# A change to a kernel

A Trainium2 kernel in raw Bass. Each change is traced through the code before it is run; then its result is given, and at the end why.

## The inputs

From the reference program:

~~~python
D_MODEL = 1024
BATCH = 1
SEQ = 512
DEPTH = 1
SB_HEADS = 8
SB_HEAD_DIM = 64
SB_WIDTH = SB_HEADS * SB_HEAD_DIM
SB_BLOCK = 128
GLA_HEADS = 4
GLA_DK = 64
GLA_DV = 128
GLA_KW = GLA_HEADS * GLA_DK
GLA_VW = GLA_HEADS * GLA_DV
GLA_RANK = 16
GLA_TAU = 16.0
GLA_CHUNK = 64
D_FF = 2816
CONV_WIDTH = 3
EPS = 1e-6
IN_SIZES = (SB_WIDTH, SB_WIDTH, SB_WIDTH,
            GLA_KW, GLA_KW, GLA_VW, GLA_VW,
            GLA_RANK,
            D_MODEL, D_MODEL)
IN_TOTAL = sum(IN_SIZES)
DEPTH_2 = 2
N_MIXERS = 2
N_A_LAYERS = (DEPTH_2 + 1) // 2
N_B_LAYERS = DEPTH_2 // 2
CHUNK = 128
GATE_WIDTH = D_MODEL
GATE_GROUPS = 8
GATE_GROUP_DIM = GATE_WIDTH // GATE_GROUPS
WINDOW_DILATIONS = ((128, 1), (512, 4), (2048, 16))
N_DIL_GROUPS = len(WINDOW_DILATIONS)
ATT_HEADS = 8
HEAD_DIM = 64
ATT_WIDTH = ATT_HEADS * HEAD_DIM
N_BUCKETS = 32
MAX_EXACT = N_BUCKETS // 2
REL_MAX_DISTANCE = max(w for w, _ in WINDOW_DILATIONS)
D_FF_2 = 4 * D_MODEL
NEG_INF = -1e30
def setup_inputs(seed=0):
    out = dict(first_inputs(seed))
    for name, value in second_inputs(seed + 1).items():
        if name != "x":
            out[name + "_2"] = value
    return out
def setup_inputs(seed=0):
    import zlib
    import numpy as np
    out = dict(_drawn_inputs(seed))
    spreads = {}
    factors = {'b_gate': 8.0,
     'b_alpha': 2.968,
     'gla_norm_g': 6.777,
     'norm_ffn_g': 3.176,
     'conv_b': 8.0,
     'a_ln_g_2': 2.889,
     'a_ln_b_2': 7.053}
    for name, (base, spread) in spreads.items():
        noise = np.random.default_rng([zlib.crc32(name.encode()), seed]).standard_normal(out[name].shape)
        drawn = base * np.exp(spread * noise) if base else spread * noise
        out[name] = __import__('jax').numpy.asarray(drawn.astype(out[name].dtype))
    for name, factor in factors.items():
        out[name] = (out[name] * factor).astype(out[name].dtype)
    return out
~~~

## The kernel

This version passes the check below. Parts that the changes do not touch are left out, as marked.

~~~python
import math
from contextlib import ExitStack
import numpy as np
import concourse.bass as bass
from concourse import mybir
F32 = mybir.dt.float32
F32R = mybir.dt.float32r
ALU = mybir.AluOpType
ACT = mybir.ActivationFunctionType
AX = mybir.AxisListType.X
P = 128
T = 512
D = 1024
KD = D // P
# ... lines 15 to 147 left out
        self.eng, self.sem, self.n, self.i, self.step = eng, sem, 0, None, 0
# ... lines 149 to 159 left out
def build(nc, wst, gaw, xT, prm, cst, wup, wsT, bs, rb, onehot, fdram, out):
    es = ExitStack()
    with es:
        def sb(name, shape, dt=F32, st=es):
            return st.enter_context(nc.sbuf_tensor(name, shape, dt))
        def sem(name):
            return es.enter_context(nc.semaphore(name))
# ... lines 167 to 174 left out
        ident, ones = con[:, 0, :], con[:, 1, :]
        onesr = sb("onesr", [P, P], F32R)
# ... lines 177 to 179 left out
        with ExitStack() as m1:
            ssr = sb("ssr", [P, 2, T], F32R, m1)
        sq = sb("sq", [P, 2, T])
        rtmp = sb("rtmp", [P, T])
        ssum = sb("ssum", [P, T])
# ... lines 185 to 187 left out
        def bank(b, n=1):
            return PS[:, b * T:(b + n) * T]
# ... lines 190 to 278 left out
                return sqk[:, 2 * k, :], sqk[:, 2 * k + 1, :]
            return osr[:, 2 * (k - 2), :], osr[:, 2 * (k - 2) + 1, :]
        def stick(x):
            return stk[:, x, :]
        def keep(x):
            return stk[:, 3 + x, :]
        def stick_and_keep(x, c):
            return stk[:, x:x + 4:3, c]
        def weights_pair(x):
            return (sw[:, 2, :], sw[:, 5, :]) if x == 0 else (sw[:, 3, :], sw[:, 4, :])
        def turned_bank(p, x):
            return bank(5, 3) if x and p < 3 else bank(2, 3)
        def products_bank(p, x):
            return bank((2, 3)[x] if p < 3 else (7, 2)[x])
        def bias_of(p):
            return (bias_a if p < 2 else bias_b)[:, 2 * (p % 2):2 * (p % 2) + 2, :]
        def part_bank(m):
            return bank(PART_BANKS.get(m, (A0["dilout"] + m) % 2))
        def up_bank(m):
            return bank(UP_BANKS.get(m, (A0["up10"] + m) % 2))
        def half_cols(half):
            return slice(half * T // 2, (half + 1) * T // 2)
        def half_bank(half):
            return bank((A0["down11"] + KD - 1 + half) % 2)[:, 0:T // 2]
        def half_tiles(half):
            return range(half * NT // 2, (half + 1) * NT // 2)
        def mixed_halves(g):
            return bank(2 + 2 * (g % 2), 2).rearrange("p (t h c) -> p t h c", h=2, c=P)
        def out_pair(j):
            return orr[j][:, 0, :], orr[j][:, 1, :]
        def step_bank(n):
            return bank(4 + n % 2).rearrange("p (x c) -> p x c", x=2)
        def logit_half(n):
            return bank(2, 2).rearrange("p (x h c) -> p x h c", x=2, h=2)[:, :, n % 2, :]
        def bank_logits_done(n):
            return n + 1 if n >= PAIRED else n - n % 2 + 2
        def sum_halves():
            both = bank(6)[:, 0:2 * P].rearrange("p (x h d) -> p x h d", x=2, h=2)
            return both[:, :, 0, :], both[:, :, 1, :]
        def step_out(n):
            p, part, t = step_of(n)
            o = oA[:, t, p, 0:DEN] if part else oB[:, 3 - t, p, 0:DEN]
            return o.rearrange("p (x d) -> p x d", x=2)
        def first_col(n):
            return P if step_of(n)[1:] == (1, 0) else 0
        def weigh(eng, p, parts):
            return [eng.tensor_tensor(o, o, cAB[:, k, :, p, :].unsqueeze(3).to_broadcast([P, NT, 2, DH]), ALU.mult)
                    for k, o in ((k, tile[:, :, p, 0:DEN].rearrange("p t (x d) -> p t x d", d=DH)) for k, tile in parts)]
        def hl(tile, k):
            return tile[:, 0, k, :], tile[:, 1, k, :]
        s_raw = [sem("raw0_loaded"), sem("raw1_loaded")]
        s_hi = sem("unit_hi_done")
        s_split = sem("unit_split_done")
        s_unit = sem("unit_multiplied")
        s_par = sem("params_loaded")
        s_h0 = [sem(f"h{m}_loaded") for m in range(KD)]
        s_gld = sem("decay_weights_loaded")
        s_gaz = sem("decay_weights_zeroed")
        s_gah = sem("decay_weights_hi_done")
        s_gas = sem("decay_weights_split")
        s_gam = sem("decay_rows_multiplied")
        s_fld = [sem("unit0_first_half_loaded"), sem("unit1_first_half_loaded")]
        s_fhi = sem("first_half_hi_done")
        s_fsp = sem("first_half_split")
        s_pin = sem("decay_inputs_loaded")
        s_con = sem("constants_made")
        s_wz = sem("warm_up_zeroed")
        s_cst = sem("constants_loaded")
        s_free = sem("acc_bank_free")
        s_xhi = sem("x_hi_done")
        s_x = sem("x_split_done")
        s_sqd = sem("square_done")
        s_ss = sem("square_summed")
        s_ssp = sem("square_sums_split")
        s_nmm = sem("mean_square_multiplied")
        s_nsq = sem("rms_done")
        s_rb = sem("inverse_rms_done")
        s_rbb = sem("inverse_rms_spread")
        s_r = sem("operand_split_done")
        s_dch = sem("vector_chain")
# ... lines 359 to 364 stand in the diff
        s_goc = sem("gla_outputs_half_copied")
        s_gdn = sem("gla_outputs_normed")
        s_yad = sem("branches_added")
        s_lnd = sem("v_normalized")
        s_srs = sem("sb_restarts_made")
        s_gpe = sem("gla_multiplied")
        s_gdv = sem("gla_vector_done")
        s_gac = sem("gla_scalar_done")
        s_gpo = sem("gla_masked")
        s_sqk = sem("sb_qk_split")
        s_spe = sem("sb_multiplied")
        s_svs = sem("sb_values_split")
        s_sbk = sem("sb_stick_and_keep_done")
        s_sgs = sem("sb_gate_sigmoid_done")
        s_spo = sem("sb_masked")
        s_swt = sem("sb_weights_done")
        s_swh = sem("sb_weights_hi_done")
        s_swl = sem("sb_weights_split")
        s_swp = sem("sb_output_halves_swapped")
        s_sob = sem("sb_output_copied")
        s_sig = sem("gate_sigmoid_done")
        s_cv = sem("conv_done")
        s_ge = sem("gelu_done")
        s_gns = sem("gain_products_done")
        s_gnc = sem("gain_roots_done")
        s_cts = sem("token_sums_multiplied")
        s_ctr = sem("token_rms_done")
        s_ctk = sem("token_inverse_rms_done")
        s_csp = sem("token_inverse_rms_spread")
        s_h2 = sem("first_block_normed")
        s_cac = sem("v_gelu_done")
        s_agg = sem("v_statistics_done")
        s_lns = sem("v_deviation_done")
        s_vhi = sem("v_hi_done")
        s_wsm = sem("position_sums_multiplied")
        s_bs2 = sem("position_bias_done")
        s_wsr = sem("position_weights_split")
        s_grw = sem("spatial_gate_rows_done")
        s_uhi = sem("gated_hi_done")
        s_spa = sem("positions_mixed")
        s_sgv = sem("positions_evicted")
        s_gu = sem("u_gelu_done")
        s_cpo = sem("position_weights_masked")
        s_cld = sem("position_inputs_loaded")
        s_ms = sem("relu_squared")
        s_dld = sem("bias_inputs_loaded")
        s_fst = sem("bias_rows_stored")
        s_bld = sem("bias_loaded")
        s_bhi = sem("bias_weights_split")
        s_boh = sem("bias_one_hot_rounded")
        s_bmm = sem("bias_rows_multiplied")
        s_bdv = sem("bias_rows_copied")
        s_dqk = sem("dilated_qk_split")
        s_dtv = sem("dilated_v_transposed")
        s_dvs = sem("dilated_v_split")
        s_dlo = sem("dilated_logits_multiplied")
        s_dof = sem("dilated_outputs_copied")
        s_min = sem("dilated_maxima_compared")
        s_mex = sem("merge_factors_done")
        s_fac = sem("first_merge_factors_ready")
        s_pmr = sem("first_pairs_merged")
        s_mrg = sem("dilated_merged")
        s_dop = sem("dilated_projection_part")
        s_otr = sem("dilated_outputs_transposed")
        s_dtr = sem("dilated_transposed")
        s_dpv = sem("dilated_values_multiplied")
        s_dad = sem("dilated_bias_added")
        s_dlg = sem("dilated_logits_done")
        s_dco = sem("dilated_outputs_half_copied")
        s_dac = sem("dilated_exp_done")
        s_dhi = sem("dilated_probs_hi_done")
        s_dsp = sem("dilated_probs_split")
        s_perm = sem("dilated_rows_permuted")
        s_out = sem("out_stored")
        s_fin = sem("out_ready")
        s_half = sem("last_half_multiplied")
        block = es.enter_context(nc.Block())
        def gla_out(x):
            return bank((5, 2)[x], 2).rearrange("p (t h c) -> p t h c", h=2, c=P)
        def sbank(x, n):
# ... lines 445 to 456 left out
        def _(sp):
# ... lines 458 to 467 left out
            sp.dma_start(con[:, :, :], cst[:, 0:2 * P].rearrange("p (a b) -> p a b", a=2)).then_inc(s_cst, 16)
# ... lines 469 to 484 left out
        def _(pe):
# ... lines 486 to 492 left out
            def x_tile(k):
                return xhi[:, k, :], xlo[:, k, :]
            def dense(u, a, groups, xs, i=None, us=0, as_=0, tick=None, banks=(0, 1), free=False):
                flat = [(g, t) for g, ts in enumerate(groups) for t in ts]
                for n, (g, (j, t, k)) in enumerate(flat):
                    if n == 0 or flat[n - 1][1][0] != j:
                        unit_ready(u + j, i, us)
                    first = n == 0 or flat[n - 1][0] != g
                    end = n + 1 == len(flat) or flat[n + 1][0] != g
                    if first and not free:
                        acc_wait(a + g - (len(banks) - 2), i, as_)
                    ins = mm3(pe, bank(banks[(a + g) % len(banks)]), w_tile((u + j) % SLOTS, t), xs(k), first, end)
                    if n + 1 == len(flat) or flat[n + 1][1][0] != j:
                        ins.then_inc(s_unit, 1)
                    if tick and n % 2:
                        tick(n // 2)
            def full(n_units):
                return [[(j, k, k) for k in range(UT)] for j in range(n_units)]
            def fresh(xs, made, count):
                def tile(k):
                    pe.wait_ge(made, count + k + 1)
                    return xs(k)
                return tile
            def two_units(u, a, xs, early, own=None):
                for ks in (range(early), range(early, UT)):
                    for j in range(2):
                        if ks[0] == 0:
                            unit_ready(u + j)
                            if own is None:
                                acc_wait(a + j)
                        for k in ks:
                            ins = mm3(pe, bank(own[j] if own else (a + j) % 2), w_tile((u + j) % SLOTS, k), xs(k), k == 0, k == UT - 1)
                        if ks[-1] == UT - 1:
                            ins.then_inc(s_unit, 1)
            def loop(name, turns, nu, groups, xs, made, count, before=None, done=0, early=0, own=None):
                u, a, g = U0[name], A0[name], len(groups)
                assert nu % SLOTS == 0 and g % 2 == 0 and done % g == 0
                if done:
                    pass
                elif early:
                    two_units(u, a, fresh(xs, made, count), early, own)
                    if own:
                        pe.wait_ge(s_free, a)
                    dense(u, a + 2, groups[2:], xs, free=own is not None)
                else:
                    dense(u, a, groups[:1], fresh(xs, made, count))
                    if before:
                        norm(before)
                        dense(u, a + 1, groups[1:2], xs)
                        dense(u, a + 2, groups[2:3], xs, banks=(THIRD_BANK,) * 2, free=True)
                        dense(u, a + 3, groups[3:], xs)
                    else:
                        dense(u, a + 1, groups[1:], xs)
                with pe.Fori(max(1, done // g), turns, 1) as i:
                    dense(u, a, groups, xs, i, nu, g)
            def over_partitions(o, hi_, lo_):
                pe.matmul(o, onesr[:, :], hi_, start=True, stop=False)
                return pe.matmul(o, onesr[:, :], lo_, start=False, stop=True)
            def norm(name):
                pe.wait_ge(s_ssp, N0[name])
                over_partitions(bank(7), ssr[:, 0, :], ssr[:, 1, :]).then_inc(s_nmm, 1)
            pe.wait_ge(s_wz, 1)
            for _ in range(WARM):
                pe.matmul(bank(7), sq[:, 0, 0:P], sq[:, 0, :], start=True, stop=True)
            for j, k in START_PRODUCTS:
                if j == "ga":
                    if k == 0:
                        pe.wait_ge(s_gas, 1)
                    pe.wait_ge(s_xhi, k + 1)
                    pe.matmul(bank(GA_BANK), ga_weights(k), xhi[:, k, :], start=k == 0, stop=False)
                    pe.wait_ge(s_x, k + 1)
                    ins = pe.matmul(bank(GA_BANK), ga_weights(k), xlo[:, k, :], start=False, stop=k == KD - 1)
                    if k == KD - 1:
                        ins.then_inc(s_gam, 1)
                else:
                    if k == 0:
                        pe.wait_ge(s_fsp, j + 1)
                    if k == KD // 2:
                        unit_ready(j)
                    ins = mm3(pe, bank(START_BANKS.get(j, A0["gla"])), w_tile(j, k), x_tile(k), k == 0, k == KD - 1)
# ... lines 573 to 581 stand in the diff
                if p:
                    pe.wait_ge(s_gdv, 4)
                else:
                    pe.wait_ge(s_free, A0["ga"] + 1)
                pe.matmul(bank(7), wu[:, p * P:(p + 1) * P], ga[:, :], start=True, stop=True).then_inc(s_gdm, 1)
            def turn(p):
                pe.wait_ge(s_free, A0["gla"] + GLA_UNITS.index(("vb", p)) + 1)
                pe.wait_ge(s_gdc, 3 * p + 3)
                if p:
                    pe.wait_ge(s_gdv, 8)
                    pe.wait_ge(s_gac, 2)
                for n, src in enumerate((gt[:, 7, :], gf[:, 2, :], gf[:, 3, :])):
                    for t in range(NT):
                        ins = pe.transpose(bank(2 + n)[:, t * P:(t + 1) * P], src[:, t * P:(t + 1) * P], ident)
                    ins.then_inc(s_gpe, 1)
                for t in range(NT):
                    c = slice(t * P, (t + 1) * P)
                    mm3_heads(pe, [(bank(5 + x)[:, c], (gqk[r, 2, c], gqk[r, 3, c]), (gqk[r, 0, c], gqk[r, 1, c]))
                                   for x, r in enumerate(HEAD_ROWS)], t == 0, (s_gpe,) if t == NT - 1 else ())
            def states(p):
                pe.wait_ge(s_gdv, 8 * p + 3)
                for x in range(2):
                    for n in range(7):
                        r = slice(64 * (n % 2), 64 * (n % 2) + 64)
                        c = slice((n // 2) * P, (n // 2 + 1) * P)
                        ins = mm3(pe, sbank(x, n),
                                  (gtok[r, 0, c], gtok[r, 1, c]), (gtok[r, 2 + 2 * x, c], gtok[r, 3 + 2 * x, c]),
                                  n < 2, True, skip_group_check=True)
                    ins.then_inc(s_gpe, 1)
            def outputs(p, q):
                if q < 2:
                    pe.wait_ge(s_gdv, 8 * p + 5 + q)
                    for t in range(NT):
                        c = slice(t * P, (t + 1) * P)
                        both = gla_out(q)[:, t, :, :]
                        pe.matmul(both, gtok[:, 2 + 2 * q, c], gatr[:, 2 * q:2 * q + 2, c], start=t % 2 == 0, stop=False,
                                  skip_group_check=True)
                        pe.matmul(both[:, 0, :], gtok[:, 3 + 2 * q, c], gatr[:, 2 * q, c], start=False, stop=True, skip_group_check=True)
                for n in range(1, 8) if q == 3 else ():
                    c = slice(n * GCH, (n + 1) * GCH)
                    half = slice((n % 2) * GCH, (n % 2 + 1) * GCH)
                    for x, r in enumerate(HEAD_ROWS):
                        pe.matmul(gla_out(x)[:, n // 2, :, half], gstr[r, 0, n, :], gqk[r, 0:2, c], start=False, stop=False,
                                  skip_group_check=True)
                    for x, r in enumerate(HEAD_ROWS):
                        ins = pe.matmul(gla_out(x)[:, n // 2, 0, half], gstr[r, 1, n, :], gqk[r, 0, c], start=False, stop=True,
                                        skip_group_check=True)
                        if n == 7:
                            ins.then_inc(s_gpe, 1)
            def norms(p):
                for x in range(2):
                    pe.wait_ge(s_gdv, 8 * p + 7 + x)
                    over_partitions(bank(5 + x), gatr[:, 2 * x, :], gatr[:, 2 * x + 1, :]).then_inc(s_gpe, 1)
            before = None
            for what, p in GLA_PLAN:
                if (what, p) in GLA_UNITS:
                    n = GLA_UNITS.index((what, p))
                    tick = None
                    if before == "outputs":
                        tick = lambda q: outputs(p_before, q)
                    if n in START_BANKS and n > 1:
                        dense(U0["gla"] + n, A0["gla"] + n, full(1), x_tile, banks=(START_BANKS[n],) * 2, free=True,
                              tick=lambda q: start_norm() if q == 0 else None)
                    elif n in BEHIND_START:
                        if BEHIND_START[n]:
                            pe.wait_ge(s_free, BEHIND_START[n])
                        dense(U0["gla"] + n, A0["gla"] + n, full(1), x_tile, free=True,
                              tick=lambda q: decay(0) if n == 3 and q == 0 else None)
                    elif n > 1:
                        dense(U0["gla"] + n, A0["gla"] + n, full(1), x_tile, tick=tick)
                elif what == "decay":
                    if p:
                        decay(p)
                elif what == "turn":
                    turn(p)
                elif what == "states":
                    states(p)
                elif what == "norms":
                    norms(p)
                before, p_before = what, p
# ... lines 662 to 743 left out
            def token_sums():
                pe.wait_ge(s_ss, S0["ffout"] + 2 * KD)
                for n, src in enumerate((ssum2, ssum)):
                    for t in range(NT):
                        ins = pe.matmul(bank(7)[:, NT * n + t:NT * n + t + 1], src[:, t * P:(t + 1) * P], ones[:, 0:1],
# ... lines 749 to 794 left out
            for n in range(2):
                ins = over_partitions(bank(4 + n), wsr[:, 0, 4 * n:4 * n + 4, :], wsr[:, 1, 4 * n:4 * n + 4, :])
# ... lines 797 to 821 left out
            def last_sums(half):
                tiles = half_tiles(half)
                for part, (made, count, src) in enumerate(((s_ss, S0["down11"] + KD - 1, ssum),
                                                           (s_sqd, S0["down11"] + KD + half, sq[:, (KD - 1) % 2, :]))):
                    pe.wait_ge(made, count)
                    for t in tiles:
                        ins = pe.matmul(bank(7)[:, t:t + 1], src[:, t * P:(t + 1) * P], ones[:, 0:1], start=part == 0 and t == tiles[0],
                                        stop=part == 1, skip_group_check=True)
                ins.then_inc(s_nmm, 1)
# ... lines 831 to 1002 left out
        def _(act):
# ... lines 1004 to 1012 left out
            def x_hi(m, xn, g, sn, i=None, s=0, mi=None):
                hm = h[:, m, :]
                if sn >= 2:
                    act.wait_ge(s_ss, at(sn - 1, i, s))
# ... lines 1017 to 1022 left out
            def rms(name):
                act.wait_ge(s_nmm, N0[name] + 1)
# ... lines 1025 to 1059 left out
            act.wait_ge(s_gam, 1)
# ... lines 1061 to 1150 left out
            with act.Fori(0, 2, 1) as i:
                for m in range(4):
# ... lines 1153 to 1156 left out
                    act.wait_ge(s_ss, at(sn, i, 8))
# ... lines 1158 to 1209 left out
            def mlp(layer, g):
                for half in range(2):
# ... lines 1212 to 1236 left out
                    else:
# ... lines 1238 to 1246 left out
                        def last_rms(half):
                            t = half_tiles(half)
                            act.wait_ge(s_nmm, N0["down11"] + 1 + half)
                            act.activation(rtok[:, t[0]:t[-1] + 1], bank(7)[:, t[0]:t[-1] + 1], ACT.Sqrt, bias=eps[:, 0:1],
                                           scale=1.0 / D).then_inc(s_nsq, 1)
                        act.wait_ge(s_ss, S0[dn] + KD - 2)
# ... lines 1253 to 1297 left out
                attend(tick)
            for m in range(KD):
                if m == 1:
                    hi(U0["dilout"] + 3)
                act.wait_ge(s_free, A0["dilout"] + 4 + m + 1)
                x_hi(m, None, G_MLP2 + 1, S0["dilout"] + m)
            hi(U0["up10"])
            hi(U0["up10"] + 1)
            rms("dilout")
            mlp(1, None)
        @block.vector
        def _(dve):
            chain = Chain(dve, s_dch)
            def lo(u, i=None, s=0):
                n = u + LOOK
                if n >= NU:
                    return
                dve.wait_ge(s_hi, at(n + 1, i, s))
                dve.tensor_tensor(wlo[:, n % SLOTS, :], raw[:, n % 2, :], whi[:, n % SLOTS, :].bitcast(F32),
                                  ALU.subtract).then_inc(s_split, 1)
            def x_lo(m, xn, g, i=None, s=0, mi=None):
                dve.wait_ge(s_xhi, at(xn + 1, i, s))
                gain = par[:, 8 * g + m:8 * g + m + 1] if mi is None else par[:, bass.ds(mi + 8 * g, 1)]
                dve.scalar_tensor_tensor(xlo[:, m, :], h[:, m, :], gain, xhi[:, m, :].bitcast(F32), ALU.mult,
                                         ALU.subtract).then_inc(s_x, 1)
            def sums_split(name):
                dve.wait_ge(s_ss, S0[name] + KD)
                split(ssr[:, 0, :], ssr[:, 1, :], ssum[:, :], s_ssp)
            def inverse_rms(name):
                dve.wait_ge(s_nsq, N0[name] + 1)
                dve.reciprocal(rbc[:, :], rtmp[:, :]).then_inc(s_rb, 1)
                dve.wait_ge(s_rb, N0[name] + 1)
            def split(hi_, lo_, src, sem_=None):
                chain(dve.tensor_copy(hi_, src))
                ins = dve.tensor_tensor(lo_, src, hi_.bitcast(F32), ALU.subtract)
                if sem_ is None:
                    chain(ins)
                else:
                    ins.then_inc(sem_, 1)
            def residual(name, turns, nu, ng, g, own=None):
                u, a = U0[name], A0[name]
                step = nu // ng
                def group(m, b, i=None):
                    for j in range(m * step, (m + 1) * step):
                        lo(u + j, i, nu)
                    dve.wait_ge(s_unit, at(u + (m + 1) * step, i, nu))
                    hm = h[:, at(m, i, ng), :]
                    dve.tensor_tensor(hm, hm, bank(b), ALU.add).then_inc(s_free, 1)
                    if g is not None:
                        x_lo(m if i is None else i * ng + m, X0[name] + m, g, i, ng, None if i is None else i * ng + m)
                if own:
                    for m in range(ng):
                        group(m, own[m] if m < len(own) else (a + m) % 2)
                with dve.Fori(1 if own else 0, turns, 1) as i:
                    for m in range(ng):
                        group(m, (a + m) % 2, i)
            def rows(u, a, dst, i=None, us=0, b=None):
                dve.wait_ge(s_unit, at(u + 1, i, us))
                dve.tensor_tensor(dst, bank(a % 2 if b is None else b), rbc[:, :], ALU.mult).then_inc(s_free, 1)
            dve.memset(sq[:, :, :], 0.0).then_inc(s_wz, 1)
            dve.wait_ge(s_par, 16)
            def first_sum(m):
                dve.wait_ge(s_sqd, m + 1)
                if m == 1:
                    dve.tensor_tensor(ssum[:, :], sq8[:, 0, :], sq8[:, 1, :], ALU.add).then_inc(s_ss, 2)
                else:
                    dve.wait_ge(s_ss, m)
                    dve.tensor_tensor(ssum[:, :], ssum[:, :], sq8[:, m, :], ALU.add).then_inc(s_ss, 1)
            for what, m in START_ORDER:
                if what == "ga":
                    dve.wait_ge(s_gah, 1)
                    dve.tensor_tensor(ga_weights()[:, :, GA:2 * GA], gaf[:, :, :], ga_weights()[:, :, 0:GA].bitcast(F32),
                                      ALU.subtract).then_inc(s_gas, 1)
                elif what == "x":
                    x_lo(m, m, G_MIX)
                else:
                    c = START_HALVES[what == "second"]
                    dve.wait_ge(s_hi if what == "second" else s_fhi, m + 1)
                    dve.tensor_tensor(wlo[:, m, c], raw[:, m, c], whi[:, m, c].bitcast(F32),
                                      ALU.subtract).then_inc(s_split if what == "second" else s_fsp, 1)
# ... lines 1378 to 1388 stand in the diff
            def normed(f):
                dve.wait_ge(s_gac, f + 1)
                o = o_gla[:, f, :]
                chain(dve.reciprocal(grm[:, f, :], grm[:, f, :]))
                dve.scalar_tensor_tensor(o, o, par[:, C_GG + f:C_GG + f + 1], grm[:, f, :], ALU.mult, ALU.mult).then_inc(s_gdn, 1)
            def outputs(p):
                for x in range(2):
                    dve.wait_ge(s_goc, 2 * p + x + 1)
                    o = o_gla[:, 2 * p + x, :]
                    o4 = o.rearrange("p (t c) -> p t c", c=P)
                    chain(dve.tensor_tensor(o4, gla_out(x)[:, :, 1, :], o4, ALU.add))
                    chain(dve.tensor_tensor(gatt[:, x, :], o, o, ALU.mult))
                    split(gatr[:, 2 * x, :], gatr[:, 2 * x + 1, :], gatt[:, x, :], s_gdv)
            before = None
            for what, p in DVE_GLA_PLAN:
                E = 11 * p
                if (what, p) in GLA_UNITS:
                    n = GLA_UNITS.index((what, p))
                    if n:
                        lo(U0["gla"] + n)
                    dst = gate(p) if what == "gate" else gf[:, ("q", "k", "va", "vb").index(what), :]
                    rows(U0["gla"] + n, A0["gla"] + n, dst, b=START_BANKS.get(n))
                elif what == "cumulate":
                    if p == 0:
                        dve.wait_ge(s_pin, 32)
                    ba = par[:, C_BA + p:C_BA + p + 1]
                    dve.wait_ge(s_gad, 2 * p + 1)
                    chain(dve.tensor_scalar(gt[:, 0, :], bank(7), ba, 0.0, ALU.add, ALU.min))
                    chain(dve.tensor_tensor(gt[:, 0, :], gt[:, 0, :], gt[:, 1, :], ALU.subtract))
                    cum = gt[:, 2, :]
                    dve.tensor_tensor_scan(cum, smask[:, :], gt[:, 0, :], 0.0, ALU.mult, ALU.add).then_inc(s_gdc, 1)
                    dve.wait_ge(s_gdc, 3 * p + 1)
                    c3 = cum.rearrange("p (n c) -> p n c", c=GCH)
                    lastc = c3[:, :, GCH - 1:GCH].to_broadcast([P, 8, GCH])
                    dve.tensor_tensor(gt[:, 3, :].rearrange("p (n c) -> p n c", c=GCH), lastc, c3, ALU.subtract).then_inc(s_gdc, 1)
                elif what == "scale":
                    dve.wait_ge(s_gad, 2 * p + 2)
                    dve.wait_ge(s_free, A0["gla"] + GLA_UNITS.index(("k", p)) + 1)
                    chain(dve.scalar_tensor_tensor(gt[:, 0, :], gf[:, 0, :], DH ** -0.5, gt[:, 4, :], ALU.mult, ALU.mult))
                    split(gqk[:, 0, :], gqk[:, 1, :], gt[:, 0, :])
                    chain(dve.tensor_tensor(gt[:, 1, :], gf[:, 1, :], gt[:, 5, :], ALU.mult))
                    split(gqk[:, 2, :], gqk[:, 3, :], gt[:, 1, :])
                    dve.tensor_tensor(gt[:, 7, :], gf[:, 1, :], gt[:, 6, :], ALU.mult).then_inc(s_gdc, 1)
                elif what == "turn":
                    for n in range(3):
                        dve.wait_ge(s_gpe, E + 1 + n)
                        split(gtok[:, 2 * n, :], gtok[:, 2 * n + 1, :], bank(2 + n), s_gdv)
                    for x in range(2):
                        dve.wait_ge(s_gpe, E + 4 + x)
                        dve.tensor_copy(gatt[:, x, :], bank(5 + x)).then_inc(s_gat, 1)
                elif what == "states":
                    for x in range(2):
                        r = slice(64 * x, 64 * x + 64)
                        dve.wait_ge(s_gpe, E + 6 + x)
                        for n in range(1, 8):
                            ds = sbank(x, n - 1)[r, :]
                            if n == 1:
                                chain(dve.tensor_copy(gst[r, 1, :], ds))
                            else:
                                chain(dve.scalar_tensor_tensor(gst[r, n, :], gst[r, n - 1, :], gt[r, 4, n * GCH - 1:n * GCH], ds,
                                                               ALU.mult, ALU.add))
                    split(gstr[:, 0, 1:8, :], gstr[:, 1, 1:8, :], gst[:, 1:8, :], s_gdv)
                    for x in range(2):
                        dve.wait_ge(s_gpo, 2 * p + x + 1)
                        split(gatr[:, 2 * x, :], gatr[:, 2 * x + 1, :], gatt[:, x, :], s_gdv)
                elif what == "normed":
                    normed(p)
                if before == "outputs":
                    outputs(p_before)
                before, p_before = what, p
            def qk(u, a, p, which=(0, 1), ahead=True):
                for j in which:
                    if ahead:
                        lo(u + j)
                    dve.wait_ge(s_unit, u + j + 1)
                    if p:
                        dve.wait_ge(s_spe, 6 * p - 3)
                    dst = sq[:, j, :]
                    dve.scalar_tensor_tensor(dst, bank((a + j) % 2), DH ** -0.5 if j == 0 else 1.0, rbc[:, :], ALU.mult,
                                             ALU.mult).then_inc(s_free, 1)
                    dve.wait_ge(s_free, a + j + 1)
                    split(sqk[:, 2 * j, :], sqk[:, 2 * j + 1, :], dst, s_sqk)
# ... lines 1471 to 1486 left out
            for p in range(4):
# ... lines 1488 to 1519 left out
                if p == 3:
                    split(*ogla_pair(2), o_gla[:, 2, :], s_r)
                    dve.wait_ge(s_spe, E + 3)
                    for k in range(2):
                        split(*ogla_pair(k), o_gla[:, k, :], s_r)
                lo(u + SB_G)
                if p == 3:
                    gate_rows()
                    split(*ogla_pair(3), o_gla[:, 3, :], s_r)
# ... lines 1529 to 1546 left out
            for j in range(KD):
# ... lines 1548 to 1552 left out
                if j == 2:
                    dve.wait_ge(s_sob, 3)
                    for k in range(3):
                        split(xhi[:, k, :], xlo[:, k, :], o_sb[:, k, :], s_r)
# ... lines 1557 to 1562 left out
                if j >= 4:
                    lo(u)
                    for m in range(2):
                        f = 2 * j + m - KD
                        dve.wait_ge(s_yad, f + 1)
                        split(yr[:, 0, f, :], yr[:, 1, f, :], yf[:, m, :], s_r)
                if j == 2:
                    output(3)
                    split(xhi[:, 3, :], xlo[:, 3, :], swapped[:, :], s_r)
# ... lines 1572 to 1578 left out
            def hidden_tile(m, i=None):
# ... lines 1580 to 1596 left out
                split(hid[:, 0, k, :], hid[:, 1, k, :], gl[:, m, :], s_r)
# ... lines 1598 to 1613 left out
            split(wsr[:, 0, :, :], wsr[:, 1, :, :], wsf[:, :, :], s_wsr)
# ... lines 1615 to 1690 left out
            def mlp(layer, g):
                for half in range(2):
# ... lines 1693 to 1697 left out
                    def up_split(m, i=None):
                        dve.wait_ge(s_ms, at(k0 + m + 1, i, 4))
                        k = m if i is None else i * 4 + m
                        split(mh[:, 0, k, :], mh[:, 1, k, :], ms[:, m % 2, :], s_r)
# ... lines 1702 to 1706 left out
                    if layer == 0:
                        for m in range(first):
                            up_unit(m, bank(THIRD_BANK if m == 2 else (A0[up] + m) % 2))
                            if m == 5 and half == 0:
# ... lines 1711 to 1715 left out
                                split(b_hi, b_lo, groups, s_bhi)
# ... lines 1717 to 1756 left out
            def out_of_bank(k):
# ... lines 1758 to 1774 left out
                split(dqk[:, o, 2 * j, :], dqk[:, o, 2 * j + 1, :], dst, s_dqk)
# ... lines 1776 to 1808 left out
            def outputs_split(j, b):
# ... lines 1810 to 1812 left out
                split(o_hi, o_lo, b3, s_r)
# ... lines 1814 to 1832 left out
            def attend(tick):
# ... lines 1834 to 1845 left out
                if tick in V_SPLIT_AT:
# ... lines 1847 to 1850 left out
                    split(dvt[:, v % 3, 0, :], dvt[:, v % 3, 1, :], bank(7), s_dvs)
# ... lines 1852 to 1905 left out
        def _(pool):
            chain = Chain(pool, s_pch)
            def sum_squares(name, tiles=KD):
                for m in range(tiles):
                    n = S0[name] + m
                    pool.wait_ge(s_sqd, n + 1)
                    if m == 0:
                        ins = pool.tensor_copy(ssum[:, :], sq[:, 0, :])
                    else:
                        pool.wait_ge(s_ss, n)
                        ins = pool.tensor_tensor(ssum[:, :], ssum[:, :], sq[:, n % 2, :], ALU.add)
                    ins.then_inc(s_ss, 1)
# ... lines 1918 to 1948 left out
            for m in range(KD):
                for n, dst in ((2 * m, ssum), (2 * m + 1, ssum2)):
# ... lines 1951 to 1953 left out
                    else:
                        pool.wait_ge(s_ss, S0["ffout"] + n - 1)
                        ins = pool.tensor_tensor(dst[:, :], dst[:, :], sq[:, n % 2, :], ALU.add)
                    ins.then_inc(s_ss, 1)
# ... lines 1958 to 1992 left out
def constants():
    keep = np.tile((np.arange(T) % GCH != 0).astype(np.float32), (P, 1))
    one = np.ones((P, P), np.float32)
# ... lines 1996 to 2067 left out
~~~

## The check

Each version is built for the chip and then run in the instruction-level simulator with its race detector on. The run must end, and the outputs must be finite and agree with the reference within bounds. A version can fail by a data race, a semaphore race, a deadlock, NaN or inf, wrong values, a read of memory that it has not written, or a refusal by the build. The simulator fills memory that was never written with NaN and refuses most reads of bytes that still belong to an earlier tile.

## Change 1, to the kernel above

~~~diff
--- before.py
+++ after.py
@@ -359,6 +359,7 @@
         s_ach = sem("scalar_chain")
         s_pch = sem("pool_chain")
         s_gat = sem("gla_scores_copied")
+        s_fss = sem("first_square_sums_split")
         s_gdm = sem("decay_multiplied")
         s_gdc = sem("decay_vector_done")
         s_gad = sem("decay_scalar_done")
@@ -573,9 +574,8 @@
                     if k == KD - 1:
                         ins.then_inc(s_unit, 1)
             def start_norm():
-                pe.wait_ge(s_cst, 16)
-                pe.wait_ge(s_ss, KD)
-                pe.matmul(bank(7), ones, ssum[:, :], start=True, stop=True).then_inc(s_nmm, 1)
+                pe.wait_ge(s_fss, 1)
+                over_partitions(bank(7), ssr[:, 0, :], ssr[:, 1, :]).then_inc(s_nmm, 1)
             def decay(p):
                 if p == 0:
                     pe.wait_ge(s_pin, 32)
@@ -1378,11 +1378,14 @@
                 for n in SUMS_BEHIND.get((what, m), ()):
                     first_sum(n)
             lo(2 - LOOK)
+            dve.wait_ge(s_cst, 16)
+            chain(dve.tensor_copy(onesr[:, :], ones))
             for n in range(5, KD):
                 first_sum(n)
+            dve.wait_ge(s_ss, KD)
+            dve.wait_ge(s_gam, 1)
+            split(ssr[:, 0, :], ssr[:, 1, :], ssum[:, :], s_fss)
             lo(0)
-            dve.wait_ge(s_cst, 16)
-            chain(dve.tensor_copy(onesr[:, :], ones))
             inverse_rms("start")
             dve.wait_ge(s_gam, 1)
             dve.tensor_tensor(ga[:, :], bank(GA_BANK)[0:2 * GA, :], rbc[0:2 * GA, :], ALU.mult).then_inc(s_free, 1)
~~~

### Trace

1. Hunks in order.
   - New semaphore `s_fss`.
   - PE `start_norm`: the waits on `s_cst` and `s_ss` and the fp32 product of `ones` with `ssum` go. In their place stand a wait on `s_fss` and two F32R matmuls of `onesr` with `ssr[:, 0/1, :]` into bank 7, with `s_nmm` +1 on the second.
   - DVE: the `s_cst` wait and `onesr` copy move ahead of `first_sum(5..7)`. New waits `s_ss >= 8` and `s_gam >= 1` and a split of `ssum` into `ssr` come before `lo(0)`.

2. Who owns the bytes of `ssr`? `ssr` is entered on `m1`, and `m1` closes before `sq = sb("sq", [P, 2, T])`. Both take 2*512*4 = 4096 bytes per partition, so `sq` can be placed on the bytes of `ssr`. The new split must therefore be checked against every early use of `sq`.

3. Early uses of `sq`: DVE `memset(sq)` gives `s_wz`, then PE runs the `WARM` matmuls reading `sq[:, 0, 0:P]` and `sq[:, 0, :]`. Can the split overwrite `sq` while PE reads it? PE issues the warm-up before `START_PRODUCTS`. `s_gam` rides on the ga matmul with k = 7. The Trainium skill's TensorE page states that matmuls start and complete in program order, so `s_gam >= 1` puts every warm-up read behind it. The DVE waits for it immediately before the split. The memset is also ordered, through `s_wz`, PE and `s_gam`.

4. Early squares: `first_sum` reads `sq8`, not `sq`. The declaration of `sq8` is left out, so its placement cannot be checked. If it did share the bytes, its reads by `first_sum` would be complete at `s_ss >= 8`.

5. Count of `s_ss`: m = 1 adds 2, giving 2; m = 2 waits 2 and gives 3; m = 5 waits 5 and gives 6; m = 7 waits 7 and gives 8. The new wait for KD = 8 is exact and also closes the DVE read of `ssum` after its own write.

6. Inside the split, `chain(dve.tensor_copy(hi_, src))` precedes the subtraction reading `hi_.bitcast(F32)`. The body of `Chain` is mostly left out, but this same helper makes dependent DVE pairs elsewhere. The subtraction increments `s_fss` once, 0 to 1, and PE waits for 1. No other printed line touches `s_fss`.

7. Is `onesr` written before PE reads it? Its copy waits for `s_cst >= 16`, goes through `chain`, and stands before the split. `s_fss` covers it. The removed PE wait on `s_cst` served `ones`, which `start_norm` no longer reads.

8. Cycle through `s_gam`? PE reaches ga k = 7 after `s_gas`, `s_xhi >= 8` and `s_x >= 8`; the DVE side comes from `START_ORDER`, ahead of the new waits. Products for units j wait for `s_fsp` and `unit_ready(j)`, fed by the first and second halves in `START_ORDER`. `start_norm` comes later, from the tick of a `dense` with n > 1; for n = 2 its unit is split by `lo(2 - LOOK)`, also ahead. Nothing printed before ga's end needs `lo(0)`. ACT's squares already had to finish before `lo(0)` in the old order, since `first_sum(5..7)` stood there.

9. Does the earlier `s_cst` wait block? The DMA is issued near the beginning of the SP block. Lines around it are left out, but no dependence on sums 5 to 7 is printed, and units 0 to 2 are already split. No cycle appears.

10. Reuse after the matmuls: DVE `inverse_rms("start")` waits for `s_nsq`, which ACT `rms` gives after `s_nmm`. `s_nmm` rides on the second matmul, so both reads of `ssr` finish before DVE passes. The later `dst = sq[:, j, :]` in `qk` is behind that. Pool's overwrite of `ssum` waits for squares made after residual work, hence after the DVE split.

11. Bank 7: first matmul `start=True, stop=False`, second `start=False, stop=True`, same columns, 512 fp32 = 2048 bytes, one bank. The warm-up writes there are earlier on PE, and the ACT reader waits for the second product. `s_nmm` still rises by one.

12. Values and legality: all-ones stationary weights and hi plus lo of the sum represent it closely; `norm` uses the same form. DVE writes F32R tiles in SBUF from SBUF inputs, and matmul operands are both F32R. One semaphore is small growth.

13. Forecast: the riskiest access is the DVE write of `ssr` over `sq` bytes still read by the warm-up, and it is closed by `dve.wait_ge(s_gam, 1)`. The residual doubt lies in the hidden `sq8` placement and the hidden SP and ACT lines. The version should pass.

Verdict before the run: it passes the check (chance of passing: 90 in 100).

### Result

The version passed the check. It also gave the right result on a Trainium2 chip.

## Why change 1 passed

A near version failed with a data race:

~~~text
RaceCondition: Single-core race (core 0)
WRITE(ssr) without proper synchronization with prior op READ(sq) which is PE instruction #2, but this WRITE is only synchronized with PE instructions through #0.
Prior Instruction I-120 :  PE Matmult out=[dt.float32@ps_set+3584:[[4096, 128], [1, 512]]] in=[dt.float32@sq_set:[[1024, 128], [1, 512]], dt.float32@sq_set:[[1024, 128], [1, 128]]] start_tensor_calc=True stop_tensor_calc=True tile_size=(128, 128) tile_position=(0, 0) 
Current Instruction I-10708 : DVE TensorCopy wait:S[square_summed]>=8 out=[dt.float32r@ssr_set:[[1024, 128], [1, 512]]] in=[dt.float32@ssum_set:[[512, 128], [1, 512]]]  update:S[vector_chain]++1
~~~

From that version to this one:

~~~diff
--- before.py
+++ after.py
@@ -1384,4 +1384,5 @@
                 first_sum(n)
             dve.wait_ge(s_ss, KD)
+            dve.wait_ge(s_gam, 1)
             split(ssr[:, 0, :], ssr[:, 1, :], ssum[:, :], s_fss)
             lo(0)
~~~

`ssr` is entered on `m1`, which closes before `sq = sb("sq", [P, 2, T])`, so the two names can share bytes: 2 x 512 x 4 = 4096 per partition each. The message confirms it by naming WRITE(ssr) against READ(sq).

The change moves a use of `ssr` into the start, where PE's warm-up matmuls still read `sq[:, 0, :]`. Without `dve.wait_ge(s_gam, 1)` the split's first copy waited only for `square_summed` >= 8. That count comes from squares and DVE adds, and carries nothing about PE's warm-up reads: the message says the write is synchronized with PE only through #0, while the read is #2, a product into `ps_set+3584`, which is 7 x 512, bank 7.

The added line waits for the increment on the last `ga` matmul. PE issues it after all `WARM` products, and the Trainium skill's TensorE page says that matmuls start and complete in program order. So `s_gam` at 1 proves the reads of `sq` finished. In the kernel before the change no start-up write of `ssr` is printed; the DVE's `s_gam` wait stood only later, before the `ga` eviction. The wait makes no printed cycle, since all that PE is shown to need from DVE up to the last `ga` product is issued before the wait.

The trace in hindsight. The forecast was right. Step 3 decided it: it found the warm-up reads of `sq` under the `ssr` bytes and closed them with `s_gam` and matmul completion order. Step 2 supplied the overlap, 4096 bytes each, which the near version's message bears out. Step 4 rested on the left-out declaration of `sq8`, step 6 on the mostly left-out body of `Chain`, and steps 8 and 9 on left-out SP and ACT lines and the value of `START_ORDER`. The passing run shows no race or deadlock from these on the checked run, and the values of the split sum held within the bounds, on the chip as well.

To carry over. When a change uses a buffer earlier than before, and its scope closed before another buffer was allocated, list the other buffer's accesses on every engine around the new write. Check that some wait carries the completion of the last one, here PE's warm-up reads; a wait for the new write's own input need not.
